# A change to a kernel

A Trainium2 kernel in raw Bass. Each change is traced through the code before it is run; then its result is given, and at the end why.

## The inputs

From the reference program:

~~~python
D_MODEL = 1024
BATCH = 1
SEQ = 512
DEPTH = 2
GRID_W = 64
CTX_LEN = 256
N_EVEN = (DEPTH + 1) // 2
N_ODD = DEPTH // 2
MLA_HEADS = 8
MLA_Q_RANK = 384
MLA_KV_RANK = 256
MLA_NOPE = 64
MLA_ROPE = 32
MLA_V = 64
MLA_QK = MLA_NOPE + MLA_ROPE
GQA_HEADS = 8
GQA_KV_HEADS = 2
GQA_DIM = 64
EVEN_SPLITS = (MLA_Q_RANK, MLA_KV_RANK, MLA_ROPE, GQA_HEADS * GQA_DIM,
               GQA_KV_HEADS * GQA_DIM, GQA_KV_HEADS * GQA_DIM)
EVEN_IN = sum(EVEN_SPLITS)
EVEN_MIX = MLA_HEADS * MLA_V + GQA_HEADS * GQA_DIM
MLSTM_HEADS = 8
MLSTM_QK = 64
MLSTM_V = 128
MLSTM_CONV = 3
MLSTM_CHUNK = 64
ODD_SPLITS = (2 * MLSTM_HEADS * MLSTM_QK, MLSTM_HEADS * MLSTM_V, MLSTM_HEADS * MLSTM_V, 4 * MLSTM_HEADS)
ODD_IN = sum(ODD_SPLITS)
D_FF = 2816
FFN_CONV = 3
Q_BLOCK = 128
ROPE_THETA = 10000.0
EPS = 1e-6
CHUNK = 64
N_A_LAYERS = DEPTH // 2
N_B_LAYERS = DEPTH - N_A_LAYERS
D_RNN = D_MODEL
N_LRU_BLOCKS = 8
LRU_BLOCK = D_RNN // N_LRU_BLOCKS
CONV_WIDTH = 4
LRU_C = 8.0
N_HEADS = 8
def setup_inputs(seed=0):
    out = dict(first_inputs(seed))
    for name, value in second_inputs(seed + 1).items():
        if name != "x":
            out[name + "_2"] = value
    return out
def setup_inputs(seed=0):
    import zlib
    import numpy as np
    out = dict(_drawn_inputs(seed))
    spreads = {}
    factors = {'norm1_g': 3.262,
     'ffn_conv_b': 7.068,
     'mla_qa_g': 8.0,
     'mla_kva_g': 7.062,
     'mla_q_g': 8.0,
     'mla_k_g': 8.0,
     'gqa_q_g': 8.0,
     'gqa_k_g': 8.0,
     'ml_conv_b': 7.579,
     'ml_out_g': 2.991,
     'ffn1_norm_2': 4.966,
     'ffn2_norm_2': 5.804,
     'mix_norm_2': 3.497,
     'rec_b_a_2': 8.0,
     'rec_b_x_2': 8.0,
     'kv_norm_2': 4.44,
     'k_norm_2': 8.0,
     'q_norm_2': 8.0,
     'lambda_q1_2': 6.787,
     'lambda_q2_2': 12.041,
     'sub_norm_2': 131.707}
    for name, (base, spread) in spreads.items():
        noise = np.random.default_rng([zlib.crc32(name.encode()), seed]).standard_normal(out[name].shape)
        drawn = base * np.exp(spread * noise) if base else spread * noise
        out[name] = __import__('jax').numpy.asarray(drawn.astype(out[name].dtype))
    for name, factor in factors.items():
        out[name] = (out[name] * factor).astype(out[name].dtype)
    return out
~~~

## The kernel

This version passes the check below. Parts that the changes do not touch are left out, as marked.

~~~python
from contextlib import ExitStack
import numpy as np
import concourse.bass as bass
from concourse import mybir
F32 = mybir.dt.float32
F32R = mybir.dt.float32r
ALU = mybir.AluOpType
ACT = mybir.ActivationFunctionType
AX = mybir.AxisListType
P = 128
D = 1024
KT = 8
NL = 512
# ... lines 14 to 21 left out
HID = 10
GROUPS = ((0, 8), (8, 16), (16, 22))
def vec_columns():
    at, n = {}, 0
# ... lines 26 to 35 left out
        at[name] = (n, k)
# ... lines 37 to 55 left out
    at, n = {}, 0
    for name, k in CONSTS:
        at[name] = (n, k)
# ... lines 59 to 64 left out
        order.extend((name, i) for i in range(len(CHUNKS[name])))
    def feed(up, down):
        at = 0
# ... lines 68 to 89 left out
class Signal:
    def __init__(self, sem):
        self.sem, self.base = sem, 0
    def at(self, n):
        return (self.sem, self.base + n) if n > 0 else None
    def past(self, n):
        self.base += n
class Program:
    def __init__(self, engine):
        self.engine, self.seen = engine, {}
    def wait_ge(self, token):
        if token is not None and self.seen.get(id(token[0]), 0) < token[1]:
            self.seen[id(token[0])] = token[1]
            self.engine.wait_ge(token[0], token[1])
class Banks:
    def __init__(self, ps, turns):
        self.ps, self.turns, self.turn, self.free, self.held = ps, turns, 0, [None] * 8, None
    def take(self, until):
        if self.turn == self.held:
            self.turn = (self.turn + 1) % self.turns
        b = self.turn
        self.turn = (b + 1) % self.turns
        return self.ps[:, b, :], self.swap(b, until)
    def hold(self, until):
        b = self.turn
        bank = self.take(until)
        self.held = b
        return bank
    def swap(self, b, until):
        before = self.free[b]
        self.free[b] = until
        return before
class Pair:
    def __init__(self, hi, lo):
        self.hi, self.lo = hi, lo
    def k(self, i):
        return self.hi[:, i, :], self.lo[:, i, :]
class Kernel:
    def __init__(self, nc, scope, weights, consts):
        self.nc, self.scope, self.weights, self.consts = nc, scope, weights, consts
        self.T, self.A, self.V, self.G, self.S = nc.tensor, nc.scalar, nc.vector, nc.gpsimd, nc.sync
        self.pe, self.act, self.dve = Program(nc.tensor), Program(nc.scalar), Program(nc.vector)
        self.pool, self.sp = Program(nc.gpsimd), Program(nc.sync)
        self.events, self.spare, self.names = {}, [], 0
        self.X = self.alloc(scope, KT, NL)
        self.XC = self.alloc(scope, KT, NC)
        self.VEC = self.alloc(scope, NVEC)
        self.MOD = self.alloc(scope, 2, 48, 2)
        self.GS = self.alloc(scope, 2, 2, 8, 2)
        self.CS = self.alloc(scope, 8, 2)
        self.RS = self.alloc(scope, NT)
        self.MN = self.alloc(scope, 8, 8)
        self.CONST = self.alloc(scope, 384)
        self.SM = self.alloc(scope, 128)
        self.TMP = self.alloc(scope, 4, NL)
        self.feed = None
        self.ident, self.ones, self.bones = (self.CONST[:, 128 * i:128 * i + 128] for i in range(3))
        self.ps = scope.enter_context(nc.psum_tensor("ps", [P, 8, 512], F32))
        self.banks = Banks(self.ps, 7)
        self.x_ready = [None] * KT
        self.xc_ready = [None] * KT
        self.arena = []
        self.fetched = 0
    def alloc(self, scope, *shape, dt=F32):
        self.names += 1
        return scope.enter_context(self.nc.sbuf_tensor(f"t{self.names}", [P, *shape], dt))
# ... lines 156 to 180 left out
class Stream:
    def __init__(self, k, ring, pairs):
        self.k, self.ring, self.pairs, self.plan = k, ring, pairs, split_plan()
        self.raw = k.alloc(k.scope, ring, SLOT)
        self.hi = k.alloc(k.scope, pairs, SLOT, dt=F32R)
        self.lo = k.alloc(k.scope, pairs, SLOT, dt=F32R)
        self.landed = [k.event(f"landed{i}") for i in range(ring)]
        self.hi_done, self.lo_done = k.event("hi_split"), k.event("lo_split")
        self.hi_next = self.lo_next = self.n = 0
        self.used = {}
        self.order = []
        self.offset = {}
        for name, sizes in CHUNKS.items():
            o = [0]
            for f in sizes:
                o.append(o[-1] + f * P)
            self.offset[name] = o
# ... lines 198 to 234 left out
class Ada:
# ... lines 236 to 238 left out
    def __init__(self, k, stream):
        self.k, self.stream = k, stream
        self.chunk, self.rows, self.cols, self.added, self.by_dve, self.by_pool, self.by_pe, self.alone = (
            k.event("ada_" + n) for n in ("chunk", "rows", "cols", "added", "by_dve", "by_pool", "by_pe", "alone"))
        self.hi, self.lo, self.row_sum, self.row_kept = (
            k.event("ada_" + n) for n in ("hi", "lo", "row_sum", "row_kept"))
        self.last, self.keep_at, self.waiting, self.batch = {}, {}, None, 0
        self.bank, self.when = {}, {}
        n = 0
        for g in range(24):
            c = g % 12
            n += 1
            if c % 2 and c // 2 in (1, 4):
                n += self.conds(g)
            self.when[g] = n
        self.placed = self.issued = 8 * self.FIRST
        self.turned = self.FIRST
        self.due, self.halves = {}, {}
        self.dve_count, self.pool_count, self.pe_count = ({8 * self.FIRST - 1: 0} for _ in range(3))
# ... lines 258 to 288 left out
        b, before = k.banks.take(self.added.at(self.when[g - 1] + 1))
        self.bank[g] = b
# ... lines 291 to 310 left out
        b, before = k.banks.take(self.added.at(self.when[g - 1] + 1 if g else 1))
        self.bank[g] = b
# ... lines 313 to 440 left out
    def sums(self, g, c):
# ... lines 442 to 504 left out
    def dve_bias(self, g):
# ... lines 506 to 518 left out
        part = c // 2
# ... lines 520 to 527 left out
def dense(k, out, w, h, kts, ready=None):
# ... lines 529 to 533 left out
        k.T.matmul(out, wh, hh, start=(i == 0), stop=False)
        k.T.matmul(out, wh, hl, start=False, stop=False)
        ins = k.T.matmul(out, wl, hh, start=False, stop=(i == len(kts) - 1))
    return ins
class Segment:
    def __init__(self, x, ready, n, at, pair, gain, shift=None):
        self.x, self.ready, self.n, self.at, self.pair, self.gain, self.shift = x, ready, n, at, pair, gain, shift
class Gather:
    def __init__(self, k, finished, ns=1):
        self.k, self.finished, self.ns = k, finished, ns
        sems = [k.event("gather_" + n) for n in ("square", "added", "table")]
        self.sem = [s.sem for s in sems]
        self.base = [s.base for s in sems]
        for s, n in zip(sems, (8 * ns, 6 * ns, 1)):
            s.past(n)
        ctx = k.TMP[:, 3, :]
        self.x = (k.X, k.XC)
        self.ACC = (k.TMP[:, 2, :], ctx[:, NC:2 * NC])
        self.slots = ((k.TMP[:, 0, :], k.TMP[:, 1, :]), (ctx[:, 0:NC], ctx[:, 0:NC]))
    def at(self, i, n):
        return (self.sem[i], self.base[i] + n) if n > 0 else None
# ... lines 555 to 558 left out
    def act(self, m, free=()):
# ... lines 560 to 570 left out
    def dve(self, m, free=()):
# ... lines 572 to 584 left out
class Norm:
    def __init__(self, k, segs, gains, gather):
        self.k, self.segs, self.gains, self.gather = k, segs, gains, gather
        self.sm, self.cs, self.sd, self.rc, self.dg, self.bc, self.xn, self.hh, self.hl = (
            k.event("norm_" + n) for n in ("sum", "columns", "root", "recip", "diagonal", "spread", "scaled", "hi",
                                           "lo"))
        self.arena = list(k.arena)
        self.nb = sum(s.n for s in segs) // P
        self.col = k.SM[:, 96:96 + self.nb]
        self.bank, self.sums = {}, None
# ... lines 595 to 604 left out
        self.sums, before = k.banks.take(self.cs.at(1))
        k.pe.wait_ge(before)
        for part in range(2):
# ... lines 608 to 624 left out
        k.A.activation(self.col, self.col, ACT.Sqrt, bias=k.eps(EPS), scale=1.0 / D).then_inc(self.sd.sem, 1)
# ... lines 626 to 653 left out
        at = [(s, si, 8 * si + kt, kt) for si, s in enumerate(self.segs) for kt in range(KT)]
# ... lines 655 to 680 left out
class Feed:
    def __init__(self, k, pair, gain, finished, summed=True, rooted=True):
        self.k, self.pair, self.gain, self.finished, self.summed = k, pair, gain, finished, summed
        names = ("hi", "lo", "square", "gathered", "sum", "root", "rstd")
        sems = [k.event("feed_" + n) for n in names]
        self.sem = [s.sem for s in sems]
        self.base = [s.base for s in sems]
        for s, n in zip(sems, (8, 8, 8 * summed, 7 * summed, *[int(summed and rooted)] * 3)):
            s.past(n)
        self.ACC, self.bank = k.TMP[:, 2, :], None
    def at(self, i, n):
        return (self.sem[i], self.base[i] + n) if n > 0 else None
# ... lines 693 to 696 left out
    def rstd(self):
        return self.at(6, 1)
    def act(self, m, free=()):
# ... lines 700 to 707 left out
    def dve(self, m, free=()):
# ... lines 709 to 713 left out
        k.V.scalar_tensor_tensor(out=self.pair.lo[:, m, :], in0=k.X[:, m, :], scalar=self.gain(m),
                                 in1=self.pair.hi[:, m, :].bitcast(F32), op0=ALU.mult, op1=ALU.subtract)\
# ... lines 716 to 725 left out
        self.bank, before = k.banks.take(self.at(5, 1))
        k.pe.wait_ge(before)
        k.pe.wait_ge(self.gathered())
        k.T.matmul(self.bank, k.ones, self.ACC, start=True, stop=True).then_inc(self.sem[4], 1)
# ... lines 730 to 934 left out
        k.banks.held = None
# ... lines 936 to 947 left out
    steps, at = [], 0
# ... lines 949 to 952 left out
        at = min(k1 + 1, FT)
# ... lines 954 to 959 left out
def modulated_ffn(k, up, down, layer, with_ctx, H=None, ada=None, following=None):
    with ExitStack() as scope:
        pairs = [H or k.alloc_pair(scope, KT, NL), k.alloc_pair(scope, HID, NL)]
# ... lines 963 to 972 left out
def half_ffn(k, up, down, spare=None, following=None):
# ... lines 974 to 976 left out
def gated_ffn(k, up, down, hid, following):
# ... lines 978 to 982 left out
    RS = k.RS[:, 0:NL]
# ... lines 984 to 1080 left out
class ProjectOut:
    def __init__(self, k, name, mixes, ready, scale, scale_ready, following=None):
        self.k, self.name, self.mixes, self.ready, self.scale, self.scale_ready = k, name, mixes, ready, scale, scale_ready
        self.done, self.res = k.event("out_done"), k.event("out_residual")
        self.c, self.ns, self.bank = k.stream.n, len(mixes), {}
        self.feed = following and following(lambda m, si: self.res.at(self.ns * m + si + 1))
# ... lines 1087 to 1133 left out
class TokenRows:
    def __init__(self, k, name, blocks, out, parts=1, scale=None, scale_ready=None):
        self.k, self.name, self.blocks, self.out, self.parts = k, name, blocks, out, parts
        self.scale, self.scale_ready = scale or (lambda bi: 1.0), scale_ready
        self.step, self.done, self.kept = k.event("rows_step"), k.event("rows_done"), k.event("rows_kept")
        self.c, self.nb, self.bank = k.stream.n, len(blocks), {}
    def pe(self, ready=None, between=None):
# ... lines 1141 to 1194 left out
class Units:
    def __init__(self, k, units, probs, turned, ready=(), values_ready=(), free=(), result=None):
        self.k, self.units, self.probs, self.turned = k, units, probs, turned
        self.ready, self.values_ready, self.free, self.result = ready, values_ready, free, result
        (self.sc, self.mx, self.neg, self.ex, self.tn, self.ea, self.ed, self.rc, self.pv, self.fin) = (
            k.event("unit_" + n) for n in ("scores", "max", "shift", "exp", "turned", "kept_a", "kept_b",
                                            "recip", "values", "result"))
        self.wide = [0]
        for u in units:
            self.wide.append(self.wide[-1] + (u["nk"] > 384))
        self.before = {}
# ... lines 1206 to 1214 left out
        before = [k.banks.swap(b, None) for b in range(8)]
# ... lines 1216 to 1226 left out
    def pe_scores(self, i):
        k, u = self.k, self.units[i]
        s, nk = 2 * (i % 2), u["nk"]
        k.pe.wait_ge(self.ex.at(i - 1))
        if nk <= 512:
            k.T.matmul(k.ps[:, s, 0:nk], u["q"], u["k"][:, 0:nk], start=True, stop=True).then_inc(self.sc.sem, 1)
        else:
            half = nk // 2
            k.T.matmul(k.ps[:, s, 0:half], u["q"], u["k"][:, 0:half], start=True, stop=True)
            k.T.matmul(k.ps[:, s + 1, 0:half], u["q"], u["k"][:, half:nk], start=True, stop=True)\
                .then_inc(self.sc.sem, 1)
# ... lines 1238 to 1306 left out
    def dve_max(self, i):
        k, nk, m = self.k, self.units[i]["nk"], self.small(i)
        s = 2 * (i % 2)
        k.dve.wait_ge(self.sc.at(i + 1))
        if nk <= 512:
            k.V.tensor_reduce(m[:, 0:1], k.ps[:, s, 0:nk], AX.X, ALU.max).then_inc(self.mx.sem, 1)
        else:
            k.V.tensor_reduce(m[:, 0:1], k.ps[:, s:s + 2, 0:nk // 2], AX.XY, ALU.max).then_inc(self.mx.sem, 1)
        k.dve.wait_ge(self.mx.at(i + 1))
        k.V.tensor_scalar(m[:, 1:2], m[:, 0:1], self.units[i]["shift"], None, ALU.mult).then_inc(self.neg.sem, 1)
# ... lines 1317 to 1322 left out
        k.banks.free[1] = k.banks.free[3] = self.ex.at(n)
        k.banks.free[5] = self.ed.at(self.wide[-1])
# ... lines 1325 to 1327 left out
def even_mixer(k):
    st, ada = k.stream, k.ada
    spans = ((NC, NL), (0, NC))
    with ExitStack() as base:
        MT = k.alloc(base, 6, 1024)
        CP = k.alloc(base, 3840)
# ... lines 1334 to 1351 left out
        with ExitStack() as scope:
            H = k.alloc_pair(scope, KT, NL)
# ... lines 1354 to 1386 left out
            def square(i, si):
                return k.TMP[:, 2 * (i % 2) + si, 0:(NL, NC)[si]]
            def raw(i):
# ... lines 1390 to 1585 left out
            def dve_program():
# ... lines 1587 to 1607 left out
                for si, (off, n) in enumerate(spans):
                    k.dve.wait_ge(kc.at(si + 1))
                    for g in range(2):
                        rows = slice(64 * g, 64 * g + 64)
                        for r in range(2):
                            k.V.tensor_tensor(KG[64 * r:64 * r + 64, g, off:off + n], raw(10)[si][rows, :],
                                              square(10, si)[rows, :], ALU.mult).then_inc(kd.sem, 1)
# ... lines 1615 to 1628 left out
        with ExitStack() as scope:
# ... lines 1630 to 1634 left out
            QS, KS = (flat[:, o:o + 768].rearrange("p (h n) -> p h n", h=8) for o in (0, 768))
# ... lines 1636 to 1675 left out
            def pe_turned(b, src, ready, banks, kept, turned):
                for half in range(2):
# ... lines 1678 to 1683 left out
                    ins.then_inc(turned.sem, 1)
# ... lines 1685 to 1715 left out
            def act_turned(b, which, banks, turned, kept):
                for half in range(2):
# ... lines 1718 to 1723 left out
                    k.act.wait_ge(turned.at(n + 1))
                    k.A.activation(dst, src, ACT.Copy, scale=gain(b, which)).then_inc(kept.sem, 1)
            def act_program():
# ... lines 1727 to 1748 left out
                k.A.activation(mla_factor, mla_factor, ACT.Sqrt).then_inc(froot.sem, 1)
            def dve_rope(b):
# ... lines 1751 to 1757 left out
                for s in range(2):
                    k.V.tensor_tensor(out[:, :, :, s, :], swapped[:, :, :, 1 - s, :],
                                      sine[:, :, s, :].unsqueeze(1).broadcast_to([P, 8, 2, 8]), ALU.mult).then_inc(qrope.sem, 1)
                k.dve.wait_ge(qrope.at(n + 3))
                k.V.tensor_tensor(x, rope_a, rope_b, ALU.add).then_inc(qrope.sem, 1)
            def dve_keys(b):
# ... lines 1764 to 1769 left out
                k.V.reciprocal(f, f).then_inc(kf.sem, 1)
# ... lines 1771 to 1774 left out
                k.V.tensor_tensor(KS[:, :, 0:64], k_bank[b].rearrange("p (h n) -> p h n", h=8),
                                  key_scaled[:, b, :].unsqueeze(2).broadcast_to([P, 8, 64]), ALU.mult).then_inc(km.sem, 1)
                k.V.tensor_tensor(KS[:, :, 64:96], KROPE[:, 32 * b:32 * b + 32].unsqueeze(1).broadcast_to([P, 8, 32]),
                                  f.unsqueeze(2).broadcast_to([P, 8, 32]), ALU.mult).then_inc(km.sem, 1)
            def dve_program():
# ... lines 1780 to 1792 left out
                k.V.tensor_tensor(f, f, q_floor.unsqueeze(2).broadcast_to([P, 6, 8]), ALU.add).then_inc(fs.sem, 1)
                k.dve.wait_ge(froot.at(1))
                k.V.reciprocal(mla_factor, mla_factor).then_inc(fs.sem, 1)
# ... lines 1796 to 1825 left out
            attend = Units(k, units, [CP[:, 768 * i:768 * i + 768] for i in range(2)],
# ... lines 1827 to 1880 left out
class RowScale:
    def __init__(self, k, HT, count, eps, summed):
        self.k, self.HT, self.count, self.eps, self.summed = k, HT, count, eps, summed
        self.root, self.rstd, self.by_act, self.by_dve = (k.event("rows_" + n) for n in ("root", "rstd", "act", "dve"))
    def tile(self, q, h):
        return self.HT[:, q, h * 128:(h + 1) * 128], self.k.SM[:, 32 + 8 * q + h:33 + 8 * q + h]
    def act(self):
        k, c = self.k, self.k.SM[:, 32:64]
        k.act.wait_ge(self.summed)
        k.A.activation(c, c, ACT.Sqrt, bias=k.eps(self.eps), scale=1.0 / self.count).then_inc(self.root.sem, 1)
        k.act.wait_ge(self.rstd.at(1))
# ... lines 1892 to 1895 left out
    def dve(self):
        k, c = self.k, self.k.SM[:, 32:64]
        k.dve.wait_ge(self.root.at(1))
        k.V.reciprocal(c, c).then_inc(self.rstd.sem, 1)
        k.dve.wait_ge(self.rstd.at(1))
# ... lines 1901 to 1911 left out
def odd_mixer(k):
# ... lines 1913 to 1915 left out
    with ExitStack() as base:
        KK = k.alloc(base, 4, NT)
        QQ = k.alloc(base, 4, NL)
        V = k.alloc(base, 6, 8 * 129)
# ... lines 1920 to 1933 left out
        def pairs(p):
# ... lines 1935 to 1938 left out
        H = k.alloc_pair(base, KT, NL)
        od, ok = k.event("ml_o_done"), k.event("ml_o_kept")
        with ExitStack() as scope:
# ... lines 1942 to 2032 left out
            def edges(d):
# ... lines 2034 to 2043 left out
                k.V.tensor_tensor(WR[pr, :].rearrange("p (b n) -> p b n", b=4), neg,
                                  EDGE[pr, 0:4].unsqueeze(2).broadcast_to(wide), ALU.subtract).then_inc(ed.sem, 1)
                k.V.tensor_scalar(GATE[pr, 0:NC], G[pr, 0:NC], k.SM[pr, 16 + d:17 + d], None, ALU.subtract)\
                    .then_inc(ed.sem, 1)
                k.V.tensor_tensor(GATE[pr, NC:NT].rearrange("p (b n) -> p b n", b=4),
                                  G[pr, NC:NT].rearrange("p (b n) -> p b n", b=4),
                                  EDGE[pr, 4:8].unsqueeze(2).broadcast_to(wide), ALU.add).then_inc(ed.sem, 1)
# ... lines 2051 to 2132 left out
        with ExitStack() as scope:
            HT = k.alloc(scope, 4, 1024)
            with ExitStack() as inner:
                spare = k.XC[:, :, :].rearrange("p a n -> p (a n)")
# ... lines 2137 to 2234 left out
                def pe_program():
                    for b in range(8):
                        k.pe.wait_ge(k.banks.swap(b, None))
# ... lines 2238 to 2260 left out
                def act_square(n):
# ... lines 2262 to 2266 left out
                    k.A.activation(SQ[:, :], HT[:, q, h * 128:(h + 1) * 128], ACT.Square,
                                   accum_out=k.SM[:, 32 + 8 * q + h:33 + 8 * q + h]).then_inc(sq.sem, 1)
# ... lines 2269 to 2293 left out
                def dve_prepare(p, x):
# ... lines 2295 to 2299 left out
                    if x in (2, 4):
                        hh = x // 4
                        for d in range(2):
                            k.dve.wait_ge(bd.at(4 * p + 2 * hh + d + 1))
                            k.V.tensor_tensor(MG[:, p % 2, 2 * hh + d, :].rearrange("p (b n) -> p b n", b=4),
                                              k.ps[:, d, :].rearrange("p (b n) -> p b n", b=4),
                                              masks[d].unsqueeze(1).broadcast_to([P, 4, 128]), ALU.add).then_inc(mg.sem, 1)
# ... lines 2307 to 2326 left out
                def dve_unit(p, x):
# ... lines 2328 to 2338 left out
                    k.V.reciprocal(m[:, 4:6], m[:, 2:4]).then_inc(rc.sem, 1)
# ... lines 2340 to 2382 left out
            def act_program():
# ... lines 2384 to 2386 left out
                for kt in range(8):
                    k.act.wait_ge(md.at(kt + 1))
                    k.A.activation(MX.hi[:, kt, :], k.TMP[:, kt % 4, :], ACT.Copy).then_inc(hh.sem, 1)
# ... lines 2390 to 2411 left out
def recurrent(k, following):
    st, source = k.stream, k.feed
    RS = k.RS[:, 0:NL]
    wo, bo, lo = (VEC_AT[n][0] for n in ("rec_conv_w_2", "rec_conv_b_2", "rec_lambda_2"))
    with ExitStack() as base:
# ... lines 2417 to 2425 left out
        with ExitStack() as scope:
# ... lines 2427 to 2464 left out
            def act_decay(m):
# ... lines 2466 to 2468 left out
                k.A.activation(k.TMP[:, 2 + m % 2, :], AA[:, m, :], ACT.Square).then_inc(a2.sem, 1)
            def act_decays():
# ... lines 2471 to 2475 left out
                for half in range(2):
                    v = MU[:, 4 * half:4 * half + 4, :]
                    k.act.wait_ge(m2.at(4 * half + 4))
                    k.A.activation(v, v, ACT.Sqrt).then_inc(mu.sem, 1)
# ... lines 2480 to 2545 left out
            def dve_program():
                softplus()
                source.dve_rstd()
                k.dve.wait_ge(source.rstd())
                for i in range(16):
# ... lines 2551 to 2553 left out
                    k.V.tensor_tensor(normed(i), bank[i], RS, ALU.mult).then_inc(sc.sem, 1)
# ... lines 2555 to 2603 left out
class RopedHeads:
    def __init__(self, k, scope, name, ready, h, gain, out, table, turn, loaded):
        self.k, self.name, self.ready, self.h, self.gain, self.out = k, name, ready, h, gain, out
        self.table, self.turn, self.loaded = table, turn, loaded
        self.done, self.sq, self.gn, self.summed, self.rt, self.u, self.cos, self.raw = (
            k.event("roped_" + n) for n in ("done", "square", "gained", "summed", "turned", "sine", "cosine", "raw"))
        self.c, self.bank, self.turn_bank = k.stream.n, {}, {}
        self.SQ, self.QT, self.U = k.alloc(scope, 2, NL), k.alloc(scope, 3, NL), k.alloc(scope, 2, NL)
    def square(self, m):
        return self.SQ[:, m % 2, :]
# ... lines 2614 to 2616 left out
        b, before = k.banks.take(self.gn.at(m + 1))
        self.bank[m] = b
# ... lines 2619 to 2621 left out
    def pe_turn(self, m):
        k = self.k
        b, before = k.banks.take(self.u.at(m + 1))
# ... lines 2625 to 2629 left out
        k.T.matmul(b, self.turn, self.QT[:, m % 3, :], start=True, stop=True).then_inc(self.rt.sem, 1)
    def act(self, m):
        k = self.k
        k.act.wait_ge(self.done.at(m + 1))
        k.act.wait_ge(self.summed.at(m - 1))
        k.A.activation(self.square(m), self.bank[m], ACT.Square).then_inc(self.sq.sem, 1)
        k.act.wait_ge(self.raw.at(m - 2))
# ... lines 2637 to 2641 left out
    def dve(self, m):
# ... lines 2643 to 2647 left out
        k.V.tensor_tensor(self.out(m), self.QT[:, m % 3, :], u, ALU.add).then_inc(self.raw.sem, 1)
# ... lines 2649 to 2652 left out
def rope_half(k, scope):
    for t in k.arena:
        k.act.wait_ge(t)
    table, turn = k.alloc(scope, 1024), k.alloc(scope, 128)
    return table, turn[:, :], [k.fetch(table[:, :], k.const("rope_2")), k.fetch(turn[:, :], k.const("rot_2"))]
def shared_kv(k, KS, VS, HB):
    source = k.feed
    with ExitStack() as scope:
        table, turn, loaded = rope_half(k, scope)
# ... lines 2662 to 2670 left out
        feed = Feed(k, HB, lambda kt: k.vec("ffn1_norm_2", 8 + kt), lambda m, si: x_ready[m], summed=False)
        made, root, rstd, spread, kf, fl, cl, cr, cf = (
            k.event("keys_" + n) for n in ("patterns", "root", "rstd", "spread", "normed", "floor", "columns", "token_root",
                                           "token_rstd"))
        factor, floor = k.SM[:, 96:100], k.SM[:, 100:101]
        rows = TokenRows(k, "wv", [(source.pair, 128 * i) for i in range(4)],
                         lambda c, tb: VS[:, tb, 512 * c:512 * c + 512], 1, lambda bi: factor[:, bi:bi + 1], cf.at(2))
        sums, before_sums = k.banks.hold(root.at(1))
        spread_bank, column_bank = {}, []
        def pe_sum(m):
            k.pe.wait_ge(before_sums)
            k.pe.wait_ge(made.at(4))
            k.pe.wait_ge(keys.sq.at(m + 1))
            k.T.matmul(sums[0:16, :], Z[:, 14 - 2 * m:30 - 2 * m], keys.square(m), start=(m == 0), stop=False)\
                .then_inc(keys.summed.sem, 1)
        def pe_floor():
            k.pe.wait_ge(fl.at(1))
            k.pe.wait_ge(source.gathered())
            k.T.matmul(sums[0:16, :], FLOOR[:, :], source.ACC, start=False, stop=True).then_inc(fl.sem, 1)
        def pe_columns():
            b, before = k.banks.take(cr.at(1))
            column_bank.append(b)
            k.pe.wait_ge(before)
            source.pe_columns(b).then_inc(cl.sem, 1)
        def pe_rest(x):
# ... lines 2696 to 2699 left out
            for m in spread_at(x):
# ... lines 2701 to 2703 left out
                k.pe.wait_ge(rstd.at(1))
# ... lines 2705 to 2718 left out
        def act_rest(x):
            if x == 1:
                k.act.wait_ge(fl.at(2))
                k.A.activation(RK[0:16, :], sums[0:16, :], ACT.Sqrt, bias=floor[0:16, :], scale=1.0 / 64)\
                    .then_inc(root.sem, 1)
        def act_program():
            for m in range(8):
# ... lines 2726 to 2728 left out
                if m == 2:
                    source.act_root()
                    k.act.wait_ge(cl.at(1))
                    k.A.activation(factor, column_bank[0][:, 0:4], ACT.Sqrt, bias=k.eps(EPS), scale=1.0 / D)\
                        .then_inc(cr.sem, 1)
            rows.act(act_rest)
        def pool_program():
# ... lines 2736 to 2741 left out
            k.G.tensor_copy(SPREAD[0:16, :, :], k.ident[0:16, 0:16].unsqueeze(2).broadcast_to([16, 16, 64]))\
                .then_inc(made.sem, 1)
            k.pool.wait_ge(made.at(4))
            k.G.memset(FLOOR[:, :], 64 * EPS / D).then_inc(fl.sem, 1)
# ... lines 2746 to 2749 left out
        def dve_rest(x):
            if x == 0:
                keys.dve(7)
            if x == 1:
                k.dve.wait_ge(root.at(1))
                k.V.reciprocal(RK[0:16, :], RK[0:16, :]).then_inc(rstd.sem, 1)
            for m in spread_at(x):
                k.dve.wait_ge(spread.at(m + 1))
                k.dve.wait_ge(keys.raw.at(m + 1))
                k.V.tensor_tensor(KS[:, m, :], KS[:, m, :], spread_bank[m], ALU.mult).then_inc(kf.sem, 1)
        def dve_program():
            k.V.memset(floor, EPS * EPS).then_inc(cf.sem, 1)
            for t in loaded:
                k.dve.wait_ge(t)
            for m in range(8):
# ... lines 2765 to 2768 left out
                if m == 4:
                    source.dve_rstd()
                    k.dve.wait_ge(cr.at(1))
                    k.V.reciprocal(factor, factor).then_inc(cf.sem, 1)
            feed.dve(7)
            rows.dve(dve_rest)
        pe_program()
        act_program()
        pool_program()
        dve_program()
        k.banks.held = None
        k.keys_ready, k.values_ready = kf.at(8), rows.ready()
        k.feed, k.rstd_ready = feed, source.rstd()
        k.arena = [rows.done.at(8), kf.at(8)]
        rows.end()
        keys.end()
# ... lines 2785 to 2794 stand in the diff
             "square"))
    def nk(self, i):
        return 128 * (self.pairs[i][1] + 1)
    def small(self, i):
        return self.k.MN[:, i % 8, :]
# ... lines 2800 to 2813 stand in the diff
                self.pe_turn(i - 2)
            if 0 <= i - 3 < n:
# ... lines 2816 to 2821 stand in the diff
            ins = k.T.matmul(k.ps[:, 2 * (i % 2) + c, 0:self.nk(i)], self.Q[r, h, q * 128:(q + 1) * 128],
                             self.KS[r, h, 0:self.nk(i)], start=True, stop=True)
        ins.then_inc(self.sc.sem, 1)
    def pe_turn(self, i):
        k = self.k
        k.pe.wait_ge(self.cm.at(i + 1))
        k.pe.wait_ge(self.kept.at(i - 1))
        for c in range(self.pairs[i][1] + 1):
            ins = k.T.transpose(k.ps[:, 4 + i % 2, 128 * c:128 * c + 128], self.probs[i % 3][:, 0, 128 * c:128 * c + 128],
                                k.ident)
        ins.then_inc(self.tn.sem, 1)
    def pe_values(self, i):
# ... lines 2834 to 2849 stand in the diff
            if i < n:
                self.act_exp(i)
            if 0 <= i - 3 < n:
                self.act_square(i - 3)
    def act_keep(self, i):
        k, nk = self.k, self.nk(i)
        k.act.wait_ge(self.tn.at(i + 1))
        k.act.wait_ge(self.pv.at(i - 2))
        k.A.activation(self.turned[i % 3][:, 0:nk], k.ps[:, 4 + i % 2, 0:nk], ACT.Copy).then_inc(self.kept.sem, 1)
# ... lines 2859 to 2864 stand in the diff
                           scale=self.RQ[:, 0, q, 2 * h + c:2 * h + c + 1], accum_out=m[:, 4 + c:5 + c])\
                .then_inc(self.ex.sem, 1)
    def act_square(self, i):
        k, (h, q) = self.k, self.pairs[i]
        k.act.wait_ge(self.fin.at(i + 1))
        k.act.wait_ge(self.sq.at(i))
        k.A.activation(k.TMP[:, 0, 0:128], self.dst(i), ACT.Square, accum_out=k.SM[:, 32 + 8 * q + h:33 + 8 * q + h])\
# ... lines 2872 to 2881 stand in the diff
            if 0 <= i - 3 < n:
                k.dve.wait_ge(self.pv.at(i - 2))
                k.dve.wait_ge(self.rc.at(i - 2))
                k.V.tensor_scalar(self.dst(i - 3), k.ps[:, 6 + (i - 3) % 2, 0:128], self.small(i - 3)[:, 6:7], None, ALU.mult)\
# ... lines 2886 to 2891 stand in the diff
        k.V.tensor_reduce(m[:, 0:2], k.ps[:, s:s + 2, 0:nk], AX.X, ALU.max).then_inc(self.mx.sem, 1)
        k.dve.wait_ge(self.mx.at(i + 1))
        k.V.tensor_tensor(m[:, 2:4], m[:, 0:2], self.RQ[:, 1, q, 2 * h:2 * h + 2], ALU.mult).then_inc(self.neg.sem, 1)
    def dve_combine(self, i):
        k, nk, m, p = self.k, self.nk(i), self.small(i), self.probs[i % 3]
        k.dve.wait_ge(self.ex.at(2 * i + 2))
        k.V.reciprocal(m[:, 6:8], m[:, 4:6]).then_inc(self.rc.sem, 1)
        k.dve.wait_ge(self.rc.at(i + 1))
        k.V.tensor_scalar(m[:, 0:1], m[:, 7:8], self.neg_lam, m[:, 4:5], ALU.mult, ALU.mult).then_inc(self.ratio.sem, 1)
        k.dve.wait_ge(self.ratio.at(i + 1))
        k.V.scalar_tensor_tensor(out=p[:, 0, 0:nk], in0=p[:, 1, 0:nk], scalar=m[:, 0:1], in1=p[:, 0, 0:nk], op0=ALU.mult,
                                 op1=ALU.add).then_inc(self.cm.sem, 1)
    def end(self):
        k, n = self.k, len(self.pairs)
        for b, t in enumerate([self.ex.at(2 * n)] * 4 + [self.kept.at(n)] * 2 + [self.fin.at(n)] * 2):
            k.banks.free[b] = t
# ... lines 2908 to 2911 left out
def diff_attention(k, KS, VS, H, following):
    source = k.feed
    with ExitStack() as base:
        Q = k.alloc(base, 8, NL)
        RQ = k.alloc(base, 2, 4, 16)
        LM = k.SM[:, 64:72]
        cols = [VEC_AT[x][0] for x in ("lambda_q1_2", "lambda_q2_2", "lambda_k1_2", "lambda_k2_2")]
        lp, ld, le, lv = (k.event("lambda_" + n) for n in ("product", "sum", "exp", "value"))
        lam_bank = []
        neg_lam, q_gain, o_gain = LM[:, 4:5], LM[:, 5:6], LM[:, 6:7]
        def lambda_pe():
            b, before = k.banks.take(le.at(1))
            lam_bank.append(b)
            k.pe.wait_ge(lp.at(1))
            k.pe.wait_ge(before)
            k.T.matmul(b[:, 0:2], k.ones[0:64, :], LM[0:64, 0:2], start=True, stop=True).then_inc(ld.sem, 1)
        def lambda_act():
            k.act.wait_ge(ld.at(1))
            k.A.activation(LM[:, 2:4], lam_bank[0][:, 0:2], ACT.Exp).then_inc(le.sem, 1)
        def lambda_dve():
            k.V.tensor_tensor(LM[0:64, 0:2], k.VEC[0:64, cols[0]:cols[0] + 2], k.VEC[0:64, cols[2]:cols[2] + 2], ALU.mult)\
                .then_inc(lp.sem, 1)
            k.dve.wait_ge(le.at(1))
            k.V.tensor_tensor(LM[:, 4:5], LM[:, 3:4], LM[:, 2:3], ALU.subtract).then_inc(lv.sem, 1)
            k.dve.wait_ge(lv.at(1))
            k.V.tensor_scalar(LM[:, 4:5], LM[:, 4:5], -LAMBDA_INIT, None, ALU.add).then_inc(lv.sem, 1)
            k.V.tensor_scalar(LM[:, 5:6], k.vec("q_norm_2"), 0.125, None, ALU.mult).then_inc(lv.sem, 1)
            k.V.tensor_scalar(LM[:, 6:7], k.vec("sub_norm_2"), 1.0 - LAMBDA_INIT, None, ALU.mult).then_inc(lv.sem, 1)
            k.dve.wait_ge(lv.at(4))
        with ExitStack() as scope:
            table, turn, loaded = rope_half(k, scope)
# ... lines 2943 to 2962 stand in the diff
                        queries.pe_main(m)
# ... lines 2964 to 2969 stand in the diff
            def act_program():
                for m in range(8):
                    k.stream.split_hi(queries.c + m + 2)
# ... lines 2973 to 2982 stand in the diff
                for m in range(8):
                    queries.pool(m)
            def dve_program():
                for m in range(9):
                    if m < 8:
                        k.stream.split_lo(queries.c + m + 2)
                    if m == 0:
# ... lines 2990 to 3028 stand in the diff
            t_sq = attend.sq.at(32)
            inner_free = [attend.fin.at(32)]
            attend.end()
        scaled = RowScale(k, HT, 128.0, SUB_EPS, t_sq)
        MX = H
        tn, hh, hl = (k.event("mix_" + n) for n in ("turned", "hi", "lo"))
        out = ProjectOut(k, "wo", [MX], lambda si, kt: hl.at(kt + 1), lambda m, si: 1.0, None, following)
        banks = []
        def pe_program():
            for t in scaled.done():
                k.pe.wait_ge(t)
            for kt in range(8):
                b, before = k.banks.take(hl.at(kt + 1))
                banks.append(b)
                k.pe.wait_ge(before)
                for q in range(4):
                    ins = k.T.transpose(b[:, q * 128:(q + 1) * 128], HT[:, q, kt * 128:(kt + 1) * 128], k.ident)
                ins.then_inc(tn.sem, 1)
            out.pe()
        def act_program():
            k.act.wait_ge(t_lam)
# ... lines 3050 to 3073 left out
def sync_program(k):
    st, ada = k.stream, k.ada
    ahead = 0
    for what in st.order:
# ... lines 3078 to 3085 left out
        else:
            dst, src = (k.X, k.xT) if what[0] == "x" else (k.XC, k.ctxT)
# ... lines 3088 to 3094 left out
def build(nc, xT, ctxT, vecs, consts, weights, outT):
    with ExitStack() as scope:
# ... lines 3097 to 3102 left out
        k.banks.turns = 8
        k.banks.swap(7, k.ada.rows.at(3))
# ... lines 3105 to 3123 left out
        with ExitStack() as kept:
            KS = k.alloc(kept, 8, NL)
            VS = k.alloc(kept, 4, 1024)
            HB = k.alloc_pair(kept, KT, NL)
            shared_kv(k, KS, VS, HB)
            half_ffn(k, "s_up11", "s_down11", HA, following("mix_norm_2", 8, HB, False))
            diff_attention(k, KS, VS, HB, following("ffn2_norm_2", 8))
# ... lines 3131 to 3273 left out
~~~

## The check

Each version is built for the chip and then run in the instruction-level simulator with its race detector on. The run must end, and the outputs must be finite and agree with the reference within bounds. A version can fail by a data race, a semaphore race, a deadlock, NaN or inf, wrong values, a read of memory that it has not written, or a refusal by the build. The simulator fills memory that was never written with NaN and refuses most reads of bytes that still belong to an earlier tile.

## Change 1, to the kernel above

~~~diff
--- before.py
+++ after.py
@@ -2785,10 +2785,10 @@
         for s, n in ((made, 4), (root, 1), (rstd, 1), (spread, 8), (kf, 8), (fl, 2), (cl, 1), (cr, 1), (cf, 2)):
             s.past(n)
 class DiffPairs:
-    def __init__(self, k, pairs, Q, KS, VS, HT, RQ, neg_lam, probs, turned, ready, values_ready, free):
-        self.k, self.pairs, self.Q, self.KS, self.VS, self.HT, self.RQ, self.neg_lam = k, pairs, Q, KS, VS, HT, RQ, neg_lam
-        self.probs, self.turned = probs, turned
-        self.ready, self.values_ready, self.free = ready, values_ready, free
+    def __init__(self, k, pairs, Q, KS, VS, RQ, neg_lam, probs, query_ready, factor_ready):
+        self.k, self.pairs, self.Q, self.KS, self.VS, self.RQ, self.neg_lam = k, pairs, Q, KS, VS, RQ, neg_lam
+        self.probs, self.query_ready, self.factor_ready = probs, query_ready, factor_ready
+        self.keys_ready, self.values_ready = k.keys_ready, k.values_ready
         (self.sc, self.hid, self.mx, self.neg, self.ex, self.rc, self.ratio, self.cm, self.tn, self.kept, self.pv, self.fin,
          self.sq) = (k.event("pair_" + n) for n in (
              "scores", "hidden", "max", "shift", "exp", "recip", "ratio", "combined", "turned", "kept", "values", "result",
@@ -2800,14 +2800,18 @@
     def dst(self, i):
         h, q = self.pairs[i]
         return self.HT[:, q, h * 128:(h + 1) * 128]
+    def pe_first(self):
+        k = self.k
+        k.pe.wait_ge(self.keys_ready)
+        for i in range(2):
+            for b in (2 * i, 2 * i + 1):
+                k.pe.wait_ge(k.banks.swap(b, None))
+            self.pe_scores(i)
     def pe_program(self):
         k, n = self.k, len(self.pairs)
-        before = [k.banks.swap(b, None) for b in range(8)]
-        for t in self.ready:
-            k.pe.wait_ge(t)
-        for t in before:
-            k.pe.wait_ge(t)
-        for i in range(n + 3):
+        for b in range(4, 8):
+            k.pe.wait_ge(k.banks.swap(b, None))
+        for i in range(2, n + 3):
             if i < n:
                 self.pe_scores(i)
             if 0 <= i - 2 < n:
@@ -2816,6 +2820,7 @@
                 self.pe_values(i - 3)
     def pe_scores(self, i):
         k, (h, q) = self.k, self.pairs[i]
+        k.pe.wait_ge(self.query_ready(h))
         k.pe.wait_ge(self.ex.at(2 * (i - 1)))
         for c in range(2):
             r = slice(64 * c, 64 * c + 64)
@@ -2834,16 +2839,13 @@
         k, (h, q) = self.k, self.pairs[i]
         k.pe.wait_ge(self.kept.at(i + 1))
         k.pe.wait_ge(self.fin.at(i - 1))
-        for t in self.values_ready:
-            k.pe.wait_ge(t)
+        k.pe.wait_ge(self.values_ready)
         for c in range(q + 1):
             ins = k.T.matmul(k.ps[:, 6 + i % 2, 0:128], self.turned[i % 3][:, 128 * c:128 * c + 128],
                              self.VS[:, c, h * 128:(h + 1) * 128], start=(c == 0), stop=(c == q))
         ins.then_inc(self.pv.sem, 1)
     def act_program(self):
-        k, n = self.k, len(self.pairs)
-        for t in self.free:
-            k.act.wait_ge(t)
+        n = len(self.pairs)
         for i in range(n + 3):
             if 0 <= i - 2 < n:
                 self.act_keep(i - 2)
@@ -2859,6 +2861,7 @@
     def act_exp(self, i):
         k, nk, m, (h, q) = self.k, self.nk(i), self.small(i), self.pairs[i]
         k.act.wait_ge(self.tn.at(i - 2))
+        k.act.wait_ge(self.factor_ready(h))
         k.act.wait_ge(self.neg.at(i + 1))
         for c in range(2):
             k.A.activation(self.probs[i % 3][:, c, 0:nk], k.ps[:, 2 * (i % 2) + c, 0:nk], ACT.Exp, bias=m[:, 2 + c:3 + c],
@@ -2872,10 +2875,8 @@
             .then_inc(self.sq.sem, 1)
     def dve_program(self):
         k, n = self.k, len(self.pairs)
-        for t in self.free:
-            k.dve.wait_ge(t)
         for i in range(n + 3):
-            if i < n:
+            if 0 < i < n:
                 self.dve_max(i)
             if 0 <= i - 1 < n:
                 self.dve_combine(i - 1)
@@ -2886,6 +2887,7 @@
                     .then_inc(self.fin.sem, 1)
     def dve_max(self, i):
         k, nk, m, (h, q), s = self.k, self.nk(i), self.small(i), self.pairs[i], 2 * (i % 2)
+        k.dve.wait_ge(self.factor_ready(h))
         k.dve.wait_ge(self.sc.at(i + 1))
         k.V.memset(k.ps[0:64, s:s + 2, nk - 64:nk], -1e30).then_inc(self.hid.sem, 1)
         k.dve.wait_ge(self.hid.at(i + 1))
@@ -2943,20 +2945,48 @@
             queries = RopedHeads(k, scope, "wq", source.ready, H, q_gain, lambda m: Q[:, m, :], table, turn, loaded)
             root, rstd, cl, fl = (k.event("queries_" + n) for n in ("root", "rstd", "columns", "floor"))
             pair = k.bones[:, 0:128:64]
+            k.banks.turn = 7
             sums, before_sums = k.banks.hold(fl.at(2))
-            floor, column_bank = k.SM[:, 96:100], []
+            floor, column_bank, late_sums = k.SM[:, 96:100], [], []
+            spare = k.XC[:, :, :].rearrange("p a n -> p (a n)")
+            probs = [spare[:, 0:1024], spare[:, 1024:2048], k.TMP[:, 2:4, :].rearrange("p a n -> p (a n)")]
+            attend = DiffPairs(k, [(h, q) for h in range(8) for q in (3, 2, 1, 0)], Q, KS, VS, RQ, neg_lam,
+                               [p.rearrange("p (a n) -> p a n", a=2) for p in probs], lambda h: queries.raw.at(h + 1),
+                               lambda h: rstd.at(2 if h < 6 else 4))
             def pe_columns():
                 b, before = k.banks.take(fl.at(1))
                 column_bank.append(b)
                 k.pe.wait_ge(before)
                 source.pe_columns(b).then_inc(cl.sem, 1)
             def pe_sum(m):
-                k.pe.wait_ge(before_sums)
+                if m == 6:
+                    k.banks.turn = 6
+                    late_sums.extend(k.banks.take(fl.at(3)))
+                b, before = (sums, before_sums) if m < 6 else late_sums
+                k.pe.wait_ge(before)
                 k.pe.wait_ge(queries.sq.at(m + 1))
                 for q in range(4):
-                    ins = k.T.matmul(sums[:, 16 * q + 2 * m:16 * q + 2 * m + 2], queries.square(m)[:, 128 * q:128 * q + 128],
+                    ins = k.T.matmul(b[:, 16 * q + 2 * m:16 * q + 2 * m + 2], queries.square(m)[:, 128 * q:128 * q + 128],
                                      pair, start=True, stop=True)
                 ins.then_inc(queries.summed.sem, 1)
+            def act_factor(part):
+                r = RQ[:, 0, :, 12 * part:12 + 4 * part]
+                k.act.wait_ge(fl.at(2 + part))
+                k.A.activation(r, r, ACT.Sqrt).then_inc(root.sem, 1)
+            def dve_mean(part):
+                o, b = slice(12 * part, 12 + 4 * part), late_sums[0] if part else sums
+                k.dve.wait_ge(queries.summed.at(8 if part else 6))
+                k.dve.wait_ge(fl.at(1))
+                k.V.scalar_tensor_tensor(out=RQ[:, 0, :, o], in0=b[:, 0:64].rearrange("p (a b) -> p a b", a=4)[:, :, o],
+                                         scalar=1.0 / 64,
+                                         in1=floor.unsqueeze(2).broadcast_to([P, 4, (12, 4)[part]]), op0=ALU.mult,
+                                         op1=ALU.add).then_inc(fl.sem, 1)
+            def dve_factor(part):
+                r, n = (RQ[:, i, :, 12 * part:12 + 4 * part] for i in range(2))
+                k.dve.wait_ge(root.at(part + 1))
+                k.V.reciprocal(r, r).then_inc(rstd.sem, 1)
+                k.dve.wait_ge(rstd.at(2 * part + 1))
+                k.V.tensor_scalar(n, r, -1.0, None, ALU.mult).then_inc(rstd.sem, 1)
             def pe_program():
                 for m in range(9):
                     if m < 8:
@@ -2964,6 +2994,8 @@
                     if m == 0:
                         lambda_pe()
                         pe_columns()
+                    if m == 8:
+                        attend.pe_first()
                     if m:
                         pe_sum(m - 1)
                         queries.pe_turn(m - 1)
@@ -2973,10 +3005,10 @@
                     if m == 0:
                         lambda_act()
                         k.act.wait_ge(lv.at(4))
+                    if m == 7:
+                        act_factor(0)
                     queries.act(m)
-                r = RQ[:, 0, :, :].rearrange("p a b -> p (a b)")
-                k.act.wait_ge(fl.at(2))
-                k.A.activation(r, r, ACT.Sqrt).then_inc(root.sem, 1)
+                act_factor(1)
             def pool_program():
                 for t in loaded:
                     k.pool.wait_ge(t)
@@ -2990,39 +3022,35 @@
                         lambda_dve()
                         for t in loaded:
                             k.dve.wait_ge(t)
+                    if m == 8:
+                        attend.dve_max(0)
+                        dve_mean(1)
                     if m:
                         queries.dve(m - 1)
                     if m == 1:
                         k.dve.wait_ge(cl.at(1))
                         k.V.tensor_scalar(floor, column_bank[0][:, 0:4], EPS / D, EPS * EPS, ALU.mult, ALU.add)\
                             .then_inc(fl.sem, 1)
-                r, n = (RQ[:, i, :, :].rearrange("p a b -> p (a b)") for i in range(2))
-                k.dve.wait_ge(queries.summed.at(8))
-                k.dve.wait_ge(fl.at(1))
-                k.V.scalar_tensor_tensor(out=RQ[:, 0, :, :], in0=sums[:, 0:64].rearrange("p (a b) -> p a b", a=4),
-                                         scalar=1.0 / 64, in1=floor.unsqueeze(2).broadcast_to([P, 4, 16]), op0=ALU.mult,
-                                         op1=ALU.add).then_inc(fl.sem, 1)
-                k.dve.wait_ge(root.at(1))
-                k.V.reciprocal(r, r).then_inc(rstd.sem, 1)
-                k.dve.wait_ge(rstd.at(1))
-                k.V.tensor_scalar(n, r, -1.0, None, ALU.mult).then_inc(rstd.sem, 1)
+                    if m == 7:
+                        dve_mean(0)
+                        dve_factor(0)
+                dve_factor(1)
             pe_program()
             act_program()
             pool_program()
             dve_program()
             k.banks.held = None
-            t_q, t_rq, t_lam = queries.raw.at(8), rstd.at(2), lv.at(4)
+            t_q, t_lam = queries.raw.at(8), lv.at(4)
+            query_ready, factor_ready = [[f(h) for h in range(8)] for f in (attend.query_ready, attend.factor_ready)]
+            attend.query_ready, attend.factor_ready = query_ready.__getitem__, factor_ready.__getitem__
             queries.end()
-            for s, n in ((lp, 1), (ld, 1), (le, 1), (lv, 4), (root, 1), (rstd, 2), (cl, 1), (fl, 2)):
+            for s, n in ((lp, 1), (ld, 1), (le, 1), (lv, 4), (root, 2), (rstd, 4), (cl, 1), (fl, 3)):
                 s.past(n)
         HT = k.alloc(base, 4, 1024)
         with ExitStack() as scope:
-            spare = k.XC[:, :, :].rearrange("p a n -> p (a n)")
-            probs = [spare[:, 0:1024], spare[:, 1024:2048], k.TMP[:, 2:4, :].rearrange("p a n -> p (a n)")]
-            turned = [k.RS[:, 0:NL], k.TMP[:, 1, :], k.alloc(scope, NL)[:, :]]
-            pairs = [(h, q) for h in range(8) for q in (3, 2, 1, 0)]
-            attend = DiffPairs(k, pairs, Q, KS, VS, HT, RQ, neg_lam, [p.rearrange("p (a n) -> p a n", a=2) for p in probs],
-                               turned, [t_q, k.keys_ready], [k.values_ready], [t_q, t_rq])
+            attend.HT, attend.turned = HT, [k.RS[:, 0:NL], k.TMP[:, 1, :], k.alloc(scope, NL)[:, :]]
+            k.act.wait_ge(t_q)
+            k.dve.wait_ge(t_q)
             attend.pe_program()
             attend.act_program()
             attend.dve_program()
~~~

### Trace

1. Hunks in order.
- `DiffPairs.__init__`: drops HT, turned and the free lists; takes `query_ready` and `factor_ready`; reads keys_ready/values_ready from k.
- New `pe_first`: waits keys, swaps banks 0-3 to None, issues scores 0 and 1. `pe_program` now swaps banks 4-7 and starts at i=2.
- `pe_scores`: adds a wait on `query_ready(h)`. `pe_values`: single wait.
- `act_program`/`dve_program`: free waits gone; `dve_max(0)` leaves the loop. `act_exp` and `dve_max` wait `factor_ready(h)`.
- `diff_attention`: `k.banks.turn = 7` before the hold; attend built early; sums of m 6,7 go to a second bank taken after `k.banks.turn = 6`; factors made in two parts (RQ columns 0:12, 12:16); root, rstd, fl counts 2, 4, 3.
- PE loop: `attend.pe_first()` at m=8, before `pe_sum(7)` and `pe_turn(7)`. DVE loop: `dve_max(0)` and `dve_mean(1)` at m=8; part 0 at m=7. ACT: `act_factor(0)` at m=7.
- After: readiness frozen, HT and turned attached, ACT and DVE wait t_q.

2. Semaphore counts. fl: floor gives 1, `dve_mean(0)` 2, `dve_mean(1)` 3. root: 1, 2. rstd: part 0 gives 1, 2; part 1 gives 3, 4, and `dve_factor(1)` waits `rstd.at(3)` between them. `factor_ready` is rstd.at(2) for h<6 (columns 0:12 = heads 0-5) and at(4) otherwise. `past` uses 3, 4, 2. These agree. The readiness functions are evaluated into lists before `queries.end()` and `past`, so later base moves do not disturb them.

3. Slices. For part 1, `slice(12, 16)`; the broadcast is [P,4,4]. For part 0, 0:12 and [P,4,12]. Sum m writes columns 16q+2m, so m 0-5 fill offsets 0-11 in the held bank and m 6,7 fill 12-15 in the late bank. Each `start=True` matmul overwrites its own columns, and only written columns are read. Consistent.

4. Could the new order deadlock? At m=8 DVE waits sc.at(1). PE reaches `pe_first` after `pe_turn(6)` and needs free[0], free[1] and the key tokens. The two bank tokens come from ACT's queries.act(7) and DVE's queries.dve(6), both ahead of DVE's `dve_max(0)`; the key token comes from `shared_kv`, earlier still. `act_factor(0)` waits fl.at(2), given at DVE m=7 after summed.at(6), which PE gives at its m=6. No cycle in the printed lines.

5. Bank rotation by hand, turns = 8. `turn = 7`, `hold`: b=7, turn becomes 0, held=7.
- m=0: main(0) bank 0, lambda 1, columns 2.
- m=1: main 3, turn(0) 4.
- m=2: main 5, turn(1) 6.
- m=3: the turn equals held, so skip to 0: main(3) 0, turn(2) 1.
- m=4: main 2, turn(3) 3.
- m=5: main 4, turn(4) 5.
- m=6: main(6) 6; turn(5) skips 7 and gets 0.
- m=7: main(7) gets 1, free[1]=gn.at(8). `pe_sum(6)` sets turn=6 and takes bank 6; before = free[6] = gn.at(7), main(6)'s release, so the late bank is guarded. turn is now 7. `pe_turn(6)` skips 7, gets bank 0, free[0]=u.at(7), turn=1.

6. m=8: no main. `pe_first` for i=0 does `k.pe.wait_ge(k.banks.swap(b, None))` on banks 0 (u.at(7)) and 1 (gn.at(8)), then scores of pair 0: `k.ps[:, 2 * (i % 2) + c, 0:self.nk(i)]`, banks 0 and 1, 512 columns since q=3. i=1 waits free[2]=gn.at(5) and free[3]=u.at(4), and fills banks 2, 3. Entry to the scores is guarded.

7. Which bank does `pe_turn(7)` then take? `b, before = k.banks.take(self.u.at(m + 1))` uses self.turn, still 1: `pe_first` uses swap, which does not move the turn, and `pe_sum(7)` takes nothing. So b = bank 1, and before = free[1] = None because the swap cleared it. The write `k.T.matmul(b, self.turn, self.QT[:, m % 3, :], start=True, stop=True)` covers all 512 columns of bank 1, where component 1 of pair 0's scores lies.

8. Does anything else hold this matmul behind the readers of bank 1? Readers are DVE's `dve_max(0)`: `k.V.memset(k.ps[0:64, s:s + 2, nk - 64:nk], -1e30)` and `tensor_reduce(m[:, 0:2], k.ps[:, s:s + 2, 0:nk], ...)`, with s=0, and later `act_exp(0)` with c=1. The PE waits before the matmul are: `pe_sum(7)`'s gn.at(7) and sq.at(8), and whatever lines 2625 to 2629 hold, which are left out; they precede a read of QT made by queries.act(7). ACT reaches queries.act(7) after fl.at(2), which DVE gives in m=7, before `dve_max(0)`. Nothing printed makes ACT's act(7) wait on hid, mx or neg of pair 0; the printed raw wait is raw.at(m - 2) = raw.at(5). In fact gn.at(8) was already awaited by PE for bank 1 before scores 0 were issued. So PE can go from the scores to this matmul while DVE does its memset or reduce in bank 1.

9. Could a hidden wait save it? `act_exp(0)` stands in `attend.act_program()`, issued on ACT after `act_factor(1)` and `k.act.wait_ge(t_q)`. t_q is raw.at(8), which needs u of turn 7, hence `pe_turn(7)` itself. So `act_exp(0)` always comes after the overwrite: a hidden PE wait for it would be a cycle. Its c=1 input is the rotation product, not scores. This makes the overwrite certain; the DVE race is what comes first in time. The Trainium skill's PSUM page also says TensorE writing and VectorE accessing one bank and quadrant at once is a collision error, with wrong data for the reader and dropped VectorE writes.

10. Remaining places. probs on XC and TMP 2,3 are first written in `act_exp`, after t_q on ACT. turned 1 and RS are written by ACT also after t_q. HT is assigned before `dst` runs. `dve_max(0)` writes MN slot 0 only. Banks 4-7 at `pe_program`: free[6]=fl.at(3), free[7]=fl.at(2), free[5]=u.at(5), all awaited. Scores 2 reuse banks 0, 1 behind ex.at(2). No second fault found.

11. Weighing. The count cycle of banks puts `pe_turn(7)` in bank 1 with a None guard, against `dve_max(0)`'s unordered memset and reduce. The race detector should report that first; if it did not, pair 0's second softmax component would carry wrong numbers. Forecast: a data race on PSUM bank 1 between the PE rotation matmul and the DVE masking and max of pair 0.

Verdict before the run: it fails with a data race (chance of passing: 4 in 100).

### Result

The version failed with a data race.

~~~text
PsumBankConflict: PSUM bank conflict (core 0): DVE WRITE(ps) and the earlier PE WRITE(ps) both use PSUM bank 1, partitions 0-31, and nothing orders them: the earlier instruction is PE instruction #14664 and engine DVE is only synchronized with PE instructions through #14657.
Prior Instruction I-26785 :  PE Matmult out=[dt.float32@ps_set+512:[[4096, 128], [1, 512]]] in=[dt.float32@t108_set+512:[[1536, 128], [1, 512]], dt.float32@t106_set:[[128, 128], [1, 128]]] start_tensor_calc=True stop_tensor_calc=True tile_size=(128, 128) tile_position=(0, 0)  update:S[s_cell_result]++1
Current Instruction I-26934 : DVE Memset wait:S[s_pair_scores]>=1 out=[dt.float32@ps_set+448:[[4096, 64], [512, 2], [1, 64]]] mode=Const constant=4048155338  update:S[s_pair_hidden]++1
~~~

## Trying a fix

Step 7 found this. PE #14664 is `pe_turn(7)`: `QT` slot 1 (`t108_set+512`) into bank 1 (`ps_set+512`). The DVE memset at `ps_set+448` is `dve_max(0)`, which spans banks 0 and 1. The rotation needs a bank outside 0-3; `k.banks.turn = 4` supplies guarded bank 4.

~~~diff
--- before.py
+++ after.py
@@ -2997,4 +2997,5 @@
                     if m == 8:
                         attend.pe_first()
+                        k.banks.turn = 4
                     if m:
                         pe_sum(m - 1)
~~~

`pe_turn(7)` now takes bank 4, guarded by gn.at(6) from main(5), and leaves u.at(8), which `pe_program` awaits before using banks 4-7. Banks 6 and 7 keep the sums, and no count moves. Later takes start at 5 instead of 2, but `attend.end()` sets every bank's release first. The remaining risk is a second fault, hidden by the first, in the early scores or the split factors; it looks small. Chance of passing: 87 in 100.

The patched version passed the check.

The pass confirms that moving `pe_turn(7)` to bank 4 cures the fault, and no second one shows in the simulator; the patched version was not run on a chip. The early scores, the early `dve_max(0)` and the split factors all stay, and the PE gains no wait on that max. Ending `pe_first` with `k.banks.turn = 4` would serve as well.

## Why change 1 failed

A bank from `take` is safe only if its release token names its last user, or if the taker is ordered after that user in some other way. The rule comes from the code of `Banks`. Before the change, `pe_program` swapped all eight banks' tokens to None only after the last rotation had taken its bank, and waited for them and `t_q` before the first scores.

A chip would be harmed. The PSUM page describes a collision error with wrong reads and dropped writes; without a collision, the rotation would still overwrite pair 0's second component before `act_exp(0)` reads it.

The trace in hindsight. The forecast before the run was right. Step 7 decided it, resting on the bank count in step 5, which recounts correctly. Step 8 named the same matmul and memset as the message.

Step 10 is false in "`dve_max(0)` writes MN slot 0 only": it also writes -1e30 to `ps[0:64, 0:2, 448:512]`, whose memset step 8 itself quotes.

Step 8 left open the waits hidden before the rotation matmul; the message settles that none orders it with the memset. Step 4's deadlock check and step 9's path through `u` lean partly on left-out bodies of `RopedHeads`. The pass of the patched version supports step 4 and the absence of a second fault in the simulator.

To carry over. When work with fixed PSUM banks is moved ahead of the last rotating `take`, run the turn by hand through the remaining takes, and check that none lands on a bank whose release token was cleared by `swap(b, None)`, unless the taker is ordered after that bank's last user in some other way.
